# A change to a kernel

A Trainium2 kernel in raw Bass. Each change is traced through the code before it is run; then its result is given, and at the end why.

## The inputs

From the reference program:

~~~python
D_MODEL = 1024
BATCH = 1
SEQ = 256
DEPTH = 2
HEAD_DIM = 64
ROPE_DIM = HEAD_DIM // 4
ROPE_THETA = 500000.0
NORM_EPS = 1e-6
Q_BLOCK = 128
A_HEADS = D_MODEL // 128
A_WIDTH = A_HEADS * HEAD_DIM
A_PATTERNS = ((128, 1), (512, 4), (2048, 16))
B_WIDTH = D_MODEL - A_WIDTH
B_GROUP = 16
B_GROUPS = B_WIDTH // B_GROUP
B_STATE = 64
DT_MIN = 1e-3
DT_MAX = 1e-1
C_HEADS = D_MODEL // HEAD_DIM
C_NOPE = HEAD_DIM - ROPE_DIM
C_VDIM = HEAD_DIM
C_LATENT = D_MODEL // 4
IDX_HEADS = 8
IDX_DIM = 64
TOPK_MAX = 256
C_SPLITS = (C_HEADS * ROPE_DIM, C_HEADS * C_NOPE, C_LATENT, ROPE_DIM, IDX_HEADS * IDX_DIM, IDX_DIM)
C_IN = sum(C_SPLITS) + IDX_HEADS
FF_DENSE = ((8 * D_MODEL // 3 + 127) // 128) * 128
N_EXPERTS = 8
TOP_K_EXPERTS = 2
FF_EXPERT = 7 * D_MODEL // 2
kernel_name = 'hybrid_dilated_s5_dsa_moe_adaln'
~~~

The reference program's inputs, by name, type and shape:

~~~text
x: float32 [1, 256, 1024]
c: float32 [1, 1024]
w_ada: float32 [2, 1024, 6144]
b_ada: float32 [2, 6144]
g_mix: float32 [2, 1024]
g_ffn: float32 [2, 1024]
g_final: float32 [1024]
e_w_in: float32 [1, 1024, 2048]
e_w_out: float32 [1, 1024, 1024]
s5_a_re: float32 [1, 32, 64]
s5_a_im: float32 [1, 32, 64]
s5_log_dt: float32 [1, 32]
s5_b_re: float32 [1, 32, 64, 16]
s5_b_im: float32 [1, 32, 64, 16]
s5_c_re: float32 [1, 32, 16, 64]
s5_c_im: float32 [1, 32, 16, 64]
s5_d: float32 [1, 32, 16]
s5_w_glu: float32 [1, 512, 512]
s5_b_glu: float32 [1, 512]
ff_w_gate: float32 [1, 1024, 2816]
ff_w_up: float32 [1, 1024, 2816]
ff_w_down: float32 [1, 2816, 1024]
o_w_in: float32 [1, 1024, 1880]
o_w_out: float32 [1, 1024, 1024]
mla_g_kv: float32 [1, 256]
mla_w_uk: float32 [1, 256, 16, 48]
mla_w_uv: float32 [1, 256, 16, 64]
moe_w_router: float32 [1, 1024, 8]
moe_b_router: float32 [1, 8]
moe_w_gate: float32 [1, 8, 1024, 3584]
moe_w_up: float32 [1, 8, 1024, 3584]
moe_w_down: float32 [1, 8, 3584, 1024]
~~~

## The kernel

This version passes the check below. Parts that the changes do not touch are left out, as marked.

~~~python
import numpy as np
from contextlib import ExitStack
import concourse.bass as bass
from concourse import mybir
F32 = mybir.dt.float32
F32R = mybir.dt.float32r
U32 = mybir.dt.uint32
I32 = mybir.dt.int32
ALU = mybir.AluOpType
ACT = mybir.ActivationFunctionType
AX = mybir.AxisListType
P = 128
D = 1024
S = 256
NT = S // P
KD = D // P
# ... lines 17 to 30 left out
FF = 2816
FW = 512
FB = (FF + FW - 1) // FW
FL = FF - (FB - 1) * FW
# ... lines 35 to 40 left out
NCI = 4
NS0, NS1 = 5, 7
# ... lines 43 to 53 left out
C_ID, C_ONE, C_TRI = 0, P, 2 * P
# ... lines 55 to 96 left out
        self.eng, self.sem, self.n = eng, sem, 0
# ... lines 98 to 114 left out
def trunk(nc, A, out):
    ctx = ExitStack()
    with ctx:
        def sb(name, shape, dt=F32):
            return ctx.enter_context(nc.sbuf_tensor(name, shape, dt))
        def sem(name):
            return ctx.enter_context(nc.semaphore(name))
        cst = sb("cst", [P, NC])
        h = sb("h", [P, NT, D])
        gate_row = sb("gate_row", [P, 2, D])
        ring = sb("ring", [P, NS0, SLOT])
# ... lines 126 to 129 left out
        mod_b = sb("mod_b", [P, 2, KD])
# ... lines 131 to 141 left out
        y_rows = nc.dram_tensor("y_rows", (P + 2 * S, D), F32, kind="Internal").ap()
        hn_rows = nc.dram_tensor("hn_rows", (S, D), F32, kind="Internal").ap()
        AT_UT, AT_ADA, AT_WIDE, AT_WORK = 0, KD * S, KD * S + 6 * D, KD * S + 6 * D + 2 * SLOT
# ... lines 145 to 149 left out
        ada = at("ada", AT_ADA, [P, 6 * D])
        phase_buf = at("phase_buf", AT_WIDE, [P, 2, SLOT])
        work = at("work", AT_WORK, [P, WORK])
        ring_more = at("ring_more", AT_UT, [P, NS1 - NS0, SLOT])
        w_hi = at("w_hi", AT_WIDE, [P, NB, CHUNK], F32R)
        w_lo = at("w_lo", AT_WIDE + NB * CHUNK, [P, NB, CHUNK], F32R)
        ps = [ctx.enter_context(nc.psum_tensor(f"ps{i}", [P, 512], F32)) for i in range(8)]
        ident = cst[:, C_ID:C_ID + P]
# ... lines 158 to 182 left out
        hn = W0.take(NT, D)
        qk_tok = hn
# ... lines 185 to 192 left out
        WA = Region(ada, 6 * D)
# ... lines 194 to 228 left out
        x_in = sem("x_in")
# ... lines 230 to 234 left out
        bias_in = sem("bias_in")
        tables_in = sem("tables_in")
        dt_ready = sem("dt_ready")
        cs_ready = sem("cs_ready")
# ... lines 239 to 245 stand in the diff
        part_ready = sem("part_ready")
        gemv_steps, gemv_done = sem("gemv_steps"), sem("gemv_done")
        hi_ready, lo_ready, chunk_done = sem("hi_ready"), sem("lo_ready"), sem("chunk_done")
        dve_steps, act_steps, pool_steps = sem("dve_steps"), sem("act_steps"), sem("pool_steps")
        c_ready = sem("c_ready")
        mod_summed = sem("mod_summed")
        mod_ready = sem("mod_ready")
        gate_ready = sem("gate_ready")
        h_ready = sem("h_ready")
        rms_ready = sem("rms_ready")
        hn_ready = sem("hn_ready")
# ... lines 257 to 266 left out
        kn_ready = sem("kn_ready")
        v_ready = sem("v_ready")
        idxT_done = sem("idxT_done")
        idxT_ready = sem("idxT_ready")
# ... lines 271 to 277 stand in the diff
        member_ready = sem("member_ready")
        pos_done = sem("pos_done")
        sel_ready = sem("sel_ready")
        gather_done = sem("gather_done")
# ... lines 282 to 292 left out
        experts_done = sem("experts_done")
# ... lines 294 to 307 left out
        W1.take(2 * KD * S - NT * D)
        assert W1.at >= NT * D + 2 * KD * S
# ... lines 310 to 320 left out
        WA1 = Region(ada, 6 * D)
        qT1 = WA1.take(8, S)
        kT1 = WA1.take(8, S)
        v1 = WA1.take(NT, D)
# ... lines 325 to 328 left out
        W2 = Region(work, WORK, NT * D + 2 * KD * S)
# ... lines 330 to 334 left out
        W3 = Region(work, WORK, NT * D)
# ... lines 336 to 342 left out
        y_sb = W3.take(D)
        y_hi = at("y_hi", AT_WORK + W3.at, [P, D], F32R)
        y_lo = at("y_lo", AT_WORK + W3.at - D, [P, D], F32R)
        W3.take(D)
# ... lines 347 to 364 left out
        final_y = hn
# ... lines 366 to 368 left out
        fills = [0] * NS1
        users = {"weights": 0, "ada": 0, "gemv": 0, "split": 0}
        last = [None] * NS1
        def slot_ap(s):
            return ring[:, s, :] if s < NS0 else ring_more[:, s - NS0, :]
        def push(slot, pieces, user):
            before = last[slot]
            fills[slot] += 16 * len(pieces)
            chunks = users["split"]
            users[user] += NCI if user == "split" else 1
            last[slot] = (user, users[user])
            stream.append((slot, pieces, before))
            return slot, fills[slot], chunks
        def block_ap(slot, k, n):
            return slot_ap(slot)[:, 0:k * n].rearrange("p (k n) -> p k n", k=k)
        n_item = [0]
        def item(srcs, k, n, user):
            s = n_item[0] % NS0
# ... lines 387 to 390 left out
        def ada_item(layer, sec, half, user="ada"):
            a = sec * D + half * 512
            got = item(w_ada[layer, :, a:a + 512], KD, 512, user)
            ada_items.append((got, (layer * 6 + sec) * KD + half * 4))
# ... lines 395 to 397 left out
        for sec, half in HALVES[:4]:
# ... lines 399 to 402 left out
        for sec, half in HALVES[4:]:
            ada_item(0, sec, half)
        e_out = [item(A["e_w_out"][0, :, i * 512:(i + 1) * 512], KD, 512, "weights") for i in range(2)]
        def ff_pieces(kind, b, slot, n=FW):
            if kind in ("gate", "up"):
                return [(block_ap(slot, KD, n), kp(A["ff_w_" + kind][0])[:, :, bass.ds(b * FW, n)])]
            return [(block_ap(slot, n // P, D), kp(A["ff_w_down"][0, bass.ds(b * FW, n), :]))]
        FFK = ("gate", "down", "up")
        ff_slot = {k: (n_item[0] + j) % NS0 for k, j in (("gate", 0), ("up", 1), ("down", 3))}
# ... lines 412 to 422 left out
        for (sec, half), back in zip(HALVES1[2:8], (3, 1) * 3):
# ... lines 424 to 432 left out
        for k in FFK:
            fills[ff_slot[k]] += 16 * (FB - 1)
        users["split"] += CB * (FB - 1)
# ... lines 436 to 438 left out
        ff_last = ff_static(("down",), FB - 1, FL)
        NQI, NCK, NQ0, NQ1 = IH * HD, LAT + ROPE + HD + IH, 256 + 2 * NOPE, 7 * NOPE
        o_w_in = kp(A["o_w_in"][0])
        def o_item(n, *cols):
            s = n_item[0] % NS0
# ... lines 444 to 449 left out
        o_qi = o_item(NQI, (1296, NQI))
        o_ck = o_item(NCK, (1024, LAT + ROPE), (1808, HD + IH))
        o_q = [o_item(NQ0, (0, NQ0)), o_item(NQ1, (NQ0, NQ1)), o_item(NQ1, (NQ0 + NQ1, NQ1))]
        s = n_item[0] % NS0
# ... lines 454 to 458 left out
        for sec, half in HALVES1[8:]:
# ... lines 460 to 463 left out
        moe_order = [(n_item[0] + j) % NS0 for j in range(NS0)]
        moe_slot = lambda m: (moe_order + list(range(NS0, NS1)))[m % NS1]
# ... lines 466 to 468 left out
        for b in range(1, MB):
            moe_items += [("gate", b), ("up", b), ("down", b - 1)]
        moe_items += [("down", MB - 1)]
        NI = len(moe_items)
        assert NI % NS1 == 0
        PER = NI // NS1
        CE = NCI * NI
        moe_at = {it: i for i, it in enumerate(moe_items)}
        def ff_chunk_of(n):
            return lambda slot, c: (slot_ap(slot)[:, 2 * c * n:(2 * c + 2) * n], P)
        def ff_half_chunk(slot, c):
            return slot_ap(slot)[:, c * 512:(c + 1) * 512], P
        def moe_chunk(slot, c):
            return slot_ap(slot)[:, c * CHUNK:(c + 1) * CHUNK], P
        def y_slot_of(b):
            return slot_ap(moe_slot(NI - NS1))[:, b * D:(b + 1) * D]
        used = {"weights": weights_used, "ada": ada_done, "gemv": gemv_done, "split": lo_ready}
# ... lines 486 to 517 left out
        exp_ready = sem("exp_ready")
        rden_ready = sem("rden_ready")
        p_ready = sem("p_ready")
        pT_done = sem("pT_done")
# ... lines 522 to 534 stand in the diff
                slot, pieces, before = entry
                if before is not None:
                    sp.wait_ge(used[before[0]], before[1])
                for dst, src in pieces:
                    sp.dma_start(dst, src).then_inc(fill[slot], 16)
# ... lines 540 to 552 left out
            def ff_load(k, b, n=FW):
                pieces = ff_pieces("down", b - 1, ff_slot[k]) if k == "down" else ff_pieces(k, b, ff_slot[k], n)
                for dst, src in pieces:
                    sp.dma_start(dst, src).then_inc(fill[ff_slot[k]], 16)
# ... lines 557 to 559 left out
            mid_at = {(2 + i // 2, ("down", "up")[i % 2]): e for i, e in enumerate(static_mid)}
            for b in range(2, FB):
                for k in FFK:
                    sp.wait_ge(lo_ready, (b - 2) * CB + (ff_chunks1 + ff_chunk[k] + NCI))
                    ff_load(k, b, FW if b < FB - 1 else FL)
# ... lines 565 to 568 left out
            def moe_load(m, j, e):
                kind, b = moe_items[m]
                s = moe_slot(m)
                if kind == "down":
                    src = A["moe_w_down"][0, bass.ds(e, 1), b * 512 + j * 256:b * 512 + (j + 1) * 256, :]
                    dst = block_ap(s, 4, D)[:, 2 * j:2 * j + 2, :]
# ... lines 575 to 578 left out
            for m in range(NS0):
# ... lines 580 to 584 left out
            for m in range(NS0, NS1):
                for j in range(2):
                    moe_load(m, j, 0)
            def moe_wait(m, j, e):
                sp.wait_ge(lo_ready, e * CE + (moe_c0 + NCI * (m - NS1) + 2 * (j + 1)))
            with sp.Fori(0, E - 1) as e:
                for m in range(NS1, NI):
# ... lines 592 to 594 left out
                for m in range(NS1):
# ... lines 596 to 598 left out
            for m in range(NS1, NI):
# ... lines 600 to 602 left out
            m_back = NI - NS1
            y_slot = slot_ap(moe_slot(m_back)).rearrange("p (b d) -> p b d", d=D)
            moe_wait(m_back + NS1, 1, E - 1)
# ... lines 606 to 624 left out
        def _(pool):
# ... lines 626 to 689 left out
            pool.wait_ge(hn_ready, NT * 2)
# ... lines 691 to 694 left out
            pool.wait_ge(hn_ready, NT * 4)
            pool.dma_start(hn_rows.rearrange("(t p) d -> p t d", p=P), hn).then_inc(rows_stored, 16)
# ... lines 697 to 705 left out
            pool.wait_ge(h_ready, 12)
            pool.dma_start(gate_row[:, 0, :], A["g_final"].unsqueeze(0).broadcast_to([P, D])).then_inc(late_in, 16)
# ... lines 708 to 714 left out
        def _(pe):
            mm = nc.tensor.matmul
# ... lines 717 to 721 left out
            def mm3(o, xh, xl, wh, wl, start, stop):
                mm(o, xh, wh, start=start, stop=False)
                mm(o, xh, wl, start=False, stop=False)
                return mm(o, xl, wh, start=False, stop=stop)
            def tr(o, i):
                n = i.shape[0]
                return nc.tensor.transpose(o, i, ident[0:n, 0:n])
            def s5_transposes():
                pe.wait_ge(s5_pads, 8)
                for i, bank in enumerate((5, 6, 7, 4)):
                    if i == 3:
                        pe.wait_ge(mod_ready, 1)
                    pad = (b_pad, c_pad)[i // 2]
                    for t in range(4):
                        w = tr(ps[bank][:, t * P:(t + 1) * P], pad[:, i % 2, t, :])
                    w.then_inc(s5_padT, 1)
            def matvec(i, bank):
                (ap, got), row = ada_items[i]
                arrived(got)
                for k in range(KD):
                    j = 32 * (k % 4)
                    w = mm(ps[bank][j:j + 32, :], c_col[:, k:k + 1].broadcast_to([P, 32]), ap[:, k, :],
                           start=k < 4, stop=False, tile_position=(0, j))
                    if k == 0:
                        release(w)
                for q in range(4):
                    j = 32 * q
# ... lines 749 to 754 stand in the diff
                    w = mm(ps[bank][:, c + q:c + q + 1], part[:, q * P:(q + 1) * P], sel_col, start=True, stop=True)
                return w
            def gemv_columns(i, bank, c):
                row = ada_items[i][1]
                mm(ps[bank][:, c:c + 4], bias_rows[0:BROWS, :], ident[0:BROWS, row:row + 4], start=True, stop=False)
                for q in range(4):
                    w = mm(ps[bank][:, c + q:c + q + 1], parts1[:, i - 12, q * P:(q + 1) * P], ones[:, 0:1],
                           start=False, stop=q == 3)
                return w
            def gemv_gate(i, bank):
                pe.wait_ge(gemv_done, i - 11)
                row = ada_items[i][1]
                mm(ps[bank][:, :], ones, parts1[:, i - 12, :], start=True, stop=False)
                for q in range(4):
                    w = mm(ps[bank][:, q * P:(q + 1) * P], ident[0:BROWS, row + q:row + q + 1].broadcast_to([BROWS, P]),
                           bias_rows[0:BROWS, :], start=False, stop=q == 3)
                w.then_inc(mod_summed, 1)
            def gate_of(i, part, bank):
                pe.wait_ge(part_ready, i + 1)
                mm(ps[bank][:, :], sel_col.broadcast_to([P, P]), part, start=True, stop=True).then_inc(mod_summed, 1)
            def norm(n, t, base=0):
                pe.wait_ge(hn_ready, NT * n + t + 1)
                for k in range(KD):
                    w = tr(ps[base + 2 * t + k // 4][:, (k % 4) * P:(k % 4 + 1) * P], hn[:, t, k * P:(k + 1) * P])
                    if k % 4 == 3:
                        w.then_inc(hnT_done, 1)
            def norm_first():
                for t in range(NT):
                    pe.wait_ge(hn_ready, t + 1)
                    for k in range(KD):
                        c = (k % 2) * S + t * P
                        w = tr(ps[k // 2][:, c:c + P], hn[:, t, k * P:(k + 1) * P])
                        if t == NT - 1 and k % 2:
                            w.then_inc(hnT_done, 1)
            def arrived(got):
                pe.wait_ge(fill[got[0]], got[1])
            def scores_pair(n, qT_, kT_, pair, first=False):
                if not first:
                    pe.wait_ge(max_ready, n)
                for t in range(NT):
                    for i in range(2):
                        r = slice(HD * i, HD * i + HD)
                        w = mm(ps[i][:, KOFF[t]:KOFF[t] + KEYS[t]], qT_[r, pair, t * P:(t + 1) * P],
# ... lines 798 to 809 left out
            def weigh_pair(n, v, pair, cat0):
# ... lines 811 to 814 left out
                for cols, keys, tile_, first, last_ in ((slice(0, P), slice(0, P), 0, True, True),
                                                        (slice(P, S), slice(P, S), 0, True, False),
                                                        (slice(P, S), slice(S, KW), 1, False, True)):
                    for i in range(2):
                        hd = slice((2 * pair + i) * HD, (2 * pair + i + 1) * HD)
                        w = mm(o[HD * i:HD * i + HD, cols], v[:, tile_, hd], pT[:, (n + i) % 2, keys], start=first, stop=last_)
# ... lines 821 to 826 left out
            mm(ps[6][:, 0:G_S5], row_one, row_dt, start=True, stop=True).then_inc(dt_ready, 1)
# ... lines 828 to 839 left out
            columns_of(3, parts0[:, 3, :], 4, 12).then_inc(mod_summed, 1)
# ... lines 841 to 843 left out
            def s_proj(c):
# ... lines 845 to 847 left out
                for k in range(KD):
                    w = mm(ps[2 + c // 2][:, (c % 2) * S:(c % 2 + 1) * S], ap[:, k, c * P:(c + 1) * P], uT[:, k, :],
# ... lines 850 to 852 left out
            def qkv(s):
# ... lines 854 to 864 left out
                w = mm(ps[(0, 2, 0)[i] + t][:, :], uT[:, k, t * P:(t + 1) * P], ap[:, k, :], start=k == 0, stop=k == KD - 1)
# ... lines 866 to 870 left out
            def drive(j):
# ... lines 872 to 879 left out
                for i in range(2):
                    w = mm(ps[(6, 4, 5)[j % 3]][:, i * S:(i + 1) * S], s5_bT[r, i, j // 4, :], s_inT[r, j // 4, :], start=True,
# ... lines 882 to 928 left out
            def ada_step(i):
                part = parts_b[:, i % 2, :]
                if i < 4:
                    columns_of(4 + i, part, 7, 4 * i).then_inc(mod_summed, 1)
                else:
                    if i == 4:
                        pe.wait_ge(mod_ready, 2)
# ... lines 936 to 938 left out
            def glu():
# ... lines 940 to 942 left out
                for c in range(4):
                    for k in range(4):
                        w = mm(ps[6 + c // 2][:, (c % 2) * S:(c % 2 + 1) * S], ap[:, k, c * P:(c + 1) * P], s5_y[:, k, :],
# ... lines 946 to 966 left out
            def e_out_part(n, t, ks):
                ap, got = e_out[n]
                arrived(got)
                for k in ks:
                    w = mm(ps[2 * n + t][:, :], catT[:, k, t * P:(t + 1) * P], ap[:, k, :], start=k == 4, stop=k == 3)
# ... lines 972 to 989 left out
            norm(1, 0, 4)
            e_out_part(1, 1, (0, 1, 2, 3))
            pending[0] = 2
            def chunk_mm(q, c, outs, xh, xl, ks, rhs, n, first, final, signal=True):
                pe.wait_ge(lo_ready, q + 1)
# ... lines 995 to 998 left out
                w.then_inc(chunk_done, 1)
# ... lines 1000 to 1007 left out
            def rows_of(q, bank, n, t, norm_n):
                for c in range(NCI):
                    pe.wait_ge(lo_ready, q + c + 1)
                    if c % 2 == 0:
                        pe.wait_ge(x_ready, 4 * (norm_n - 1) + 2 * t + c // 2 + 1)
                    for j in range(2):
                        k = 2 * c + j
                        w = mm3(ps[bank][:, 0:n], xh(k, t), xl(k, t), halves(n)(w_hi, c, j), halves(n)(w_lo, c, j),
# ... lines 1016 to 1018 left out
                    if t == NT - 1:
                        w.then_inc(chunk_done, 1)
            def ff_T(u0, n=FW):
                for t in range(NT):
                    pe.wait_ge(mid_ready, u0 + t + 1)
                    for i in range(n // P):
                        w = tr(ps[2 + t][:, i * P:(i + 1) * P], mid[:, t, i * P:(i + 1) * P])
                    w.then_inc(midT_done, 1)
            def ff_down(q, u0, first):
                pe.wait_ge(midT_ready, u0 + 2)
                for c in range(NCI):
                    pe.wait_ge(lo_ready, q + c + 1)
                    for half in range(2):
                        a = half * 512
                        for t in range(NT):
                            w = mm3(ps[4 + 2 * t + half][:, :], mT_hi[:, t, c, :], mT_lo[:, t, c, :],
# ... lines 1035 to 1048 stand in the diff
                pe.wait_ge(silu_done, u0 + 2)
                rows(q, (0, 1), n, (0, 1))
                ff_T(u0)
                rows(q, (0, 1), n, (2, 3))
                ff_down(q + NCI, u0, first)
                rows(q + 2 * NCI, (2, 3), n, range(NCI))
            rows_of(ff_first["gate"][2], 0, FW, 0, 1)
            norm(1, 1, 4)
            rows_of(ff_first["gate"][2], 1, FW, 1, 1)
            rows(ff_first["up"][2], (2, 3), FW, range(NCI))
            ff_block(0, True)
            with pe.Fori(1, FB - 2) as i:
                ff_block(i, False)
# ... lines 1062 to 1082 stand in the diff
            pe.wait_ge(ckr_copied, 2)
            for t in range(NT):
                w = tr(ps[2][:, t * P:(t + 1) * P], k_iw[:, t, 0:2 * HD])
            w.then_inc(idxT_done, 1)
# ... lines 1087 to 1093 left out
            def logits(pr):
# ... lines 1095 to 1098 left out
                for t in range(NT):
                    for i in range(2):
                        r = slice(HD * i, HD * i + HD)
                        w = mm(ps[2 + i][:, KOFF[t]:KOFF[t] + KEYS[t]], qiT[r, pr, t * P:(t + 1) * P], kiT[r, 0:KEYS[t]],
# ... lines 1103 to 1124 left out
            for i in range(4):
                t, half = i // 2, i % 2
                for k in range(2):
                    w = mm(ps[4 + i][:, 0:384], ckvT[:, k, t * P:(t + 1) * P], uk_ap[:, k, half * 384:(half + 1) * 384],
# ... lines 1129 to 1133 left out
            for i in range(4):
                t, half = i // 2, i % 2
                for k in range(2):
                    w = mm(ps[i][:, :], ckvT[:, k, t * P:(t + 1) * P], uv_ap[:, k, half * 512:(half + 1) * 512],
# ... lines 1138 to 1155 left out
            def ada_step(i):
                part = parts2[:, i % 2, :]
                if i < 2:
                    columns_of(12 + i, part, 7, 4 * i).then_inc(mod_summed, 1)
                else:
                    if i == 2:
                        pe.wait_ge(mod_ready, 4)
# ... lines 1163 to 1180 left out
            pe.wait_ge(cat_ready, 12)
            def o_out_part(n, t):
                ap, got = o_out[n]
                arrived(got)
# ... lines 1185 to 1193 stand in the diff
                    w = mm(ps[4 + 2 * t][:, 0:E], uT[:, k, t * P:(t + 1) * P], w_r[:, k, :],
                           start=k == 0, stop=k == KD - 1)
                    release(w)
                return w
# ... lines 1198 to 1201 left out
            norm(3, 0)
# ... lines 1203 to 1206 left out
            keep_busy(9, 2)
            norm(3, 1)
            keep_busy(5, 0)
# ... lines 1210 to 1212 left out
            mm(ps[5][:, 0:E], tri, member(0), start=True, stop=True)
            mm(ps[5][:, E:2 * E], ones, member(0), start=True, stop=False)
            pe.wait_ge(member_ready, 2)
            mm(ps[5][:, E:2 * E], tri, member(1), start=False, stop=True).then_inc(pos_done, 1)
            mm(ps[4][:, 2 * E:3 * E], ones, member(0), start=True, stop=False)
            mm(ps[4][:, 2 * E:3 * E], ones, member(1), start=False, stop=True).then_inc(pos_done, 1)
            def gather(g, first=False):
                pe.wait_ge(sel_ready, g + 1)
                for bank in range(2):
                    for k in range(4):
                        o = ps[6 + bank][:, k * P:(k + 1) * P]
                        d = slice((4 * bank + k) * P, (4 * bank + k + 1) * P)
                        for t in range(NT):
                            w = mm(o, hn[:, t, d], sel[:, t, :], start=t == 0, stop=t == NT - 1)
                            if first and bank == 0 and k == 0 and t == 0:
# ... lines 1228 to 1232 left out
            def slot_tokens():
                for t in range(NT):
                    w = mm(ps[3][:, 0:3], sel[:, t, :], info[:, t, :], start=t == 0, stop=t == NT - 1)
# ... lines 1236 to 1238 left out
            UF = FB * NT
            def expert(job, g, gather_next, r=None):
# ... lines 1241 to 1244 left out
                def project(kind, b, bank):
                    for c in range(NCI):
                        if kind == "gate" and b == 0 and c % 2 == 0:
                            pe.wait_ge(e_ready, g * 2 + (c // 2 + 1))
                        chunk_mm(chunks(kind, b) + c, c, [ps[bank][:, :]], eh, el, (2 * c, 2 * c + 1), halves(512), 512,
# ... lines 1250 to 1255 left out
                def down(b, cs=range(NCI)):
                    pe.wait_ge(midT_ready, unit(b) + 1)
                    for c in cs:
                        pe.wait_ge(lo_ready, chunks("down", b) + (c + 1))
# ... lines 1260 to 1263 left out
                        w.then_inc(chunk_done, 1)
                for b in range(MB):
# ... lines 1266 to 1281 left out
                    if b and b < MB - 1:
                        down(b - 1)
# ... lines 1284 to 1287 left out
                    if b == 4 and gather_next:
                        pe.wait_ge(rows_gathered, g * 16 + 16)
                        for bank in range(2):
                            for k in range(4):
                                w = tr(ps[6 + bank][:, k * P:(k + 1) * P], x_e[:, 4 * bank + k, :])
                            w.then_inc(gather_done, 1)
                down(MB - 2, (0, 1))
                transposes(MB - 1)
                down(MB - 2, (2, 3))
                down(MB - 1)
            def scatter(t, banks):
                for half in range(2):
                    n = slice(half * 512, (half + 1) * 512)
                    mm(ps[banks[half]][:, :], selT[:, t * P:(t + 1) * P], y_hi[:, n], start=True, stop=False)
                    mm(ps[banks[half]][:, :], selT[:, t * P:(t + 1) * P], y_lo[:, n], start=False,
                       stop=True).then_inc(scatter_done, 1)
            keep_busy(3, 0)
            gather(0, True)
            keep_busy(8, 0)
# ... lines 1307 to 1324 left out
        def _(act):
# ... lines 1326 to 1331 left out
            act.dma_start(ident, A["consts"][:, C_ID:C_ID + P]).then_inc(ident_in, 16)
# ... lines 1333 to 1338 left out
            act.dma_start(h[:, :, :], x_tok).then_inc(x_in, 16)
# ... lines 1340 to 1371 left out
            def s5_weights():
                for i, (dst, scale) in enumerate(((s5_bT[:, 0], 1.0), (s5_bT[:, 1], 1.0), (s5_cT[:, 0], 1.0),
                                                  (s5_cT[:, 1], -1.0), (s5_cT[:, 2], -1.0))):
                    bank = ps[(5, 6, 7, 7, 4)[i]]
                    act.wait_ge(s5_padT, (1, 2, 3, 3, 4)[i])
                    fn(dst, bank[:, :].rearrange("p (t q) -> p t q", t=4), ACT.Copy, scale=scale).then_inc(s5_wT_ready, 1)
            def part_out(i, part, bank, summed=0):
                act.wait_ge(ada_done, i + 1)
                if summed:
                    act.wait_ge(mod_summed, summed)
                fn(part, ps[bank][:, :], ACT.Copy).then_inc(part_ready, 1)
            def gate_out(row, half, bank, summed):
                act.wait_ge(mod_summed, summed)
                fn(gate_row[:, row, half * 512:(half + 1) * 512], ps[bank][:, :], ACT.Copy).then_inc(gate_ready, 1)
            def rms(src, junk, width, t):
                step(fn(junk, src, ACT.Square, accum_out=stat[:, t:t + 1]))
                step.wait()
# ... lines 1389 to 1405 stand in the diff
                    act.wait_ge(hnT_done, k // 2 + 1)
                    fn(uT[:, k, :], ps[k // 2][:, (k % 2) * S:(k % 2 + 1) * S], ACT.Identity, scale=mod_a[:, 0, k:k + 1],
                       bias=mod_b[:, 0, k:k + 1]).then_inc(uT_ready, 1)
            def norm_out(n, t, base=0):
                m = n % 2
                act.wait_ge(mod_ready, n + 1)
                act.wait_ge(hnT_done, 4 * n + 2 * t + 1)
                for k in range(4):
                    fn(uT[:, k, t * P:(t + 1) * P], ps[base + 2 * t][:, k * P:(k + 1) * P], ACT.Identity,
                       scale=mod_a[:, m, k:k + 1], bias=mod_b[:, m, k:k + 1]).then_inc(uT_ready, 1)
            def norm_hi(n, t):
                norm_out(n, t, 4)
# ... lines 1418 to 1421 left out
            def high(q, c, src, n=P):
                if not isinstance(q, int) or q >= NB:
                    act.wait_ge(chunk_done, q + 1 - NB)
                w = w_hi[0:n, c, 0:src.free_size()]
                fn(w, src, ACT.Copy).then_inc(hi_ready, 1)
            def arrived(slot, value):
                act.wait_ge(fill[slot], value)
# ... lines 1429 to 1453 left out
            norm_stats(0)
# ... lines 1455 to 1473 left out
            for i, (dst, bank) in enumerate(((qT, 2), (qT, 3), (kT, 2), (kT, 3))):
                act.wait_ge(qkT_done, i + 1)
                fn(dst[:, 2 * (i % 2):2 * (i % 2) + 2, :], ps[bank][:, :].rearrange("p (c s) -> p c s", c=2),
# ... lines 1477 to 1481 left out
            th = lambda c: hn.rearrange("p t d -> p (t d)")[:, c * S:(c + 1) * S]
# ... lines 1483 to 1510 left out
            def item_high(q, slot, value, chunk, chunks=range(NCI)):
                arrived(slot, value)
                for c in chunks:
                    high(q + c, c, *chunk(slot, c))
            def moe_high(q, slot, value, chunks=range(NCI)):
                for c in chunks:
                    act.wait_ge(half_fill[slot][c // 2], value)
                    ap, n = moe_chunk(slot, c)
                    high(q + c, c, ap, n)
            def silus(u0, w=FW):
                for t in range(NT):
                    fn(mid[:, t, 0:w], ps[t][:, 0:w], ACT.Silu).then_inc(silu_done, 1)
            def midT_high(u0, w=FW):
                for t in range(NT):
                    act.wait_ge(midT_done, u0 + t + 1)
                    fn(mT_hi[:, t, 0:w // P, :], ps[2 + t][:, 0:w].rearrange("p (i t) -> p i t", t=P), ACT.Copy).then_inc(midT_hi_ready, 1)
            def ff_block(i, w=FW):
                q = i * CB + ff_chunks1
                v = lambda k: (ff_slot[k], i * 16 + (ff_fill1[k] + 16))
                item_high(q, *v("gate"), ff_chunk_of(w))
                midT_high(i * NT)
                item_high(q + NCI, *v("down"), moe_chunk)
                act.wait_ge(chunk_done, q + NCI)
                silus(i * NT + NT, w)
                item_high(q + 2 * NCI, *v("up"), ff_chunk_of(w))
            item_high(ff_first["gate"][2], *ff_first["gate"][:2], ff_chunk_of(FW))
            roots()
            for t in range(NT):
                act.wait_ge(h_ready, 2 * t + 2)
                rms(h[:, t, :], hn[:, t, :], D, t)
                norm_hi(1, t)
            item_high(ff_first["up"][2], *ff_first["up"][:2], ff_chunk_of(FW))
            act.wait_ge(chunk_done, NCI)
            silus(0)
# ... lines 1545 to 1554 stand in the diff
                item_high(q, slot, value, ff_chunk_of(n), chunks)
            def o_rows_done(it):
                act.wait_ge(chunk_done, it[1][2] + NCI)
            def relu(i):
                act.wait_ge(logit_done, i + 1)
                if i >= 2:
                    act.wait_ge(score_added, i - 1)
                fn(sm[:, i % 2, :], ps[2 + i % 2][:, 0:KW], ACT.Relu, scale=SC).then_inc(relu_ready, 1)
            def q_out(i, banks, a, h0, n):
# ... lines 1564 to 1571 stand in the diff
            o_rows_done(o_qi)
            for t in range(NT):
                fn(q_i[:, t, :, ROPE:], heads(ps[t][:, :], 8)[:, :, ROPE:], ACT.Copy).then_inc(qi_copied, 1)
            o_high(o_q[0])
# ... lines 1576 to 1580 left out
            for t in range(NT):
                rms(ckr[:, t, 0:LAT], flat_uT[:, 3 * KW + t * LAT:3 * KW + (t + 1) * LAT], LAT, t)
            o_high(o_q[1], (0, 1))
            q_out(0, (4, 5), 256, 0, 2)
            o_high(o_q[1], (2,))
# ... lines 1586 to 1588 left out
            o_high(o_q[1], (3,))
            o_high(o_q[2], (0,))
            relu(0)
            relu(1)
            o_high(o_q[2], (1, 2))
            relu(2)
            relu(3)
            o_high(o_q[2], (3,))
# ... lines 1597 to 1639 left out
            for t in range(NT):
                act.wait_ge(h_ready, 8 + 2 * t + 2)
                rms(h[:, t, :], hn[:, t, :], D, t)
                norm_out(3, t)
# ... lines 1644 to 1647 left out
            UF = FB * NT
            def slots_in(g, halves_=(0, 1)):
                for i in halves_:
                    act.wait_ge(gather_done, g * 2 + (i + 1))
                    for k in range(4 * i, 4 * i + 4):
                        w = fn(x_e[:, k, :], ps[6 + i][:, (k % 4) * P:(k % 4 + 1) * P], ACT.Identity, scale=mod_a[:, 1, k:k + 1],
                               bias=mod_b[:, 1, k:k + 1])
# ... lines 1655 to 1659 left out
            def expert(job, g, gather_next, gate_made=False, r=None):
                def convert(kind, b, cs=range(NCI)):
                    m = moe_at[kind, b]
                    moe_high(job * CE + (moe_c0 + NCI * m), moe_slot(m), job * (16 * PER) + 16 * (m // NS1 + 1), cs)
                def silu_of(b):
                    act.wait_ge(chunk_done, job * CE + (moe_c0 + NCI * (moe_at["gate", b] + 1)))
# ... lines 1666 to 1670 left out
                for b in range(MB):
# ... lines 1672 to 1685 left out
                    if b:
                        midT_high_of(b - 1)
                        convert("down", b - 1, (0, 1))
# ... lines 1689 to 1691 left out
                        convert("down", b - 1, (2, 3))
                convert("down", MB - 1, (0,))
                midT_high_of(MB - 1)
                convert("down", MB - 1, (1,))
                if gather_next:
                    act.wait_ge(chunk_done, job * CE + (moe_c0 + NCI * (moe_at["up", MB - 1] + 1)))
                    slots_high(g + 1)
                convert("down", MB - 1, (2, 3))
# ... lines 1700 to 1722 left out
            norm_stats(4)
        @block.vector
        def _(dve):
# ... lines 1726 to 1730 left out
                step.wait()
            V.memset(row_one, 1.0)
            V.memset(eps[:, :], EPS).then_inc(eps_ready, 1)
            def columns(i, layer, summed, bank):
# ... lines 1735 to 1742 stand in the diff
                dve.wait_ge(hi_ready, q + 1)
                f = src.free_size()
                V.tensor_tensor(w_lo[0:n, c, 0:f], src, w_hi[0:n, c, 0:f].bitcast(F32), ALU.subtract).then_inc(lo_ready, 1)
            def item_low(q, slot, chunk, chunks=range(NCI)):
                for c in chunks:
                    low(q + c, c, *chunk(slot, c))
# ... lines 1749 to 1751 left out
            def norm_scale(n, t, count):
                chained(rstd(t, count))
                V.tensor_scalar(hn[:, t, :], h[:, t, :], stat[:, 4 + t:5 + t], None, ALU.mult).then_inc(hn_ready, 1)
            def norm_first_out():
                for k in (2, 3, 6, 7):
                    dve.wait_ge(hnT_done, k // 2 + 1)
                    V.tensor_scalar(uT[:, k, :], ps[k // 2][:, (k % 2) * S:(k % 2 + 1) * S], mod_a[:, 0, k:k + 1],
                                    mod_b[:, 0, k:k + 1], ALU.mult, ALU.add).then_inc(uT_ready, 1)
            def norm_out(n, t, base=0):
                m = n % 2
                dve.wait_ge(hnT_done, 4 * n + 2 * t + 2)
                for k in range(4, KD):
                    V.tensor_scalar(uT[:, k, t * P:(t + 1) * P], ps[base + 2 * t + 1][:, (k - 4) * P:(k - 3) * P],
# ... lines 1765 to 1770 stand in the diff
                    V.tensor_tensor(x_lo[:, ks, ts], uT[:, ks, ts], x_hi[:, ks, ts].bitcast(F32), ALU.subtract).then_inc(x_ready, 1)
            def rope(dst, src, t, n, sem_):
                x1, x2 = src[:, :, 0:HALF], src[:, :, HALF:ROPE]
                a, b = rope_buf[:, 0, 0:n, :], rope_buf[:, 1, 0:n, :]
# ... lines 1775 to 1816 left out
            def residual(t, gates, m, banks, base=None):
                dve.wait_ge(gate_ready, gates)
                for n in range(2):
                    if base is not None:
                        dve.wait_ge(mix_out_done, base + 2 * t + n + 1)
                    y = ps[banks[n]][:, :]
                    chained(V.tensor_tensor(y, y, gate_row[:, m, n * 512:(n + 1) * 512], ALU.mult))
                    x = h[:, t, n * 512:(n + 1) * 512]
                    V.tensor_tensor(x, x, y, ALU.add).then_inc(h_ready, 1)
# ... lines 1826 to 1845 left out
            def level(n):
# ... lines 1847 to 1856 left out
                if n == NLEV - 1:
                    columns(0, 0, 1, 4)
                    dve.wait_ge(mod_ready, 1)
# ... lines 1860 to 1886 left out
            for t in range(NT):
                norm_scale(0, t, t + 1)
# ... lines 1889 to 1933 left out
            for pair in range(A_HEADS // 2):
# ... lines 1935 to 1940 left out
                for c in ((), (0, 1), (2, 3), ())[pair]:
                    t = hn.rearrange("p t d -> p (t d)")[:, c * S:(c + 1) * S]
# ... lines 1943 to 1948 left out
            item_low(ff_first["gate"][2], ff_first["gate"][0], ff_chunk_of(FW))
            for t in range(NT):
                residual(t, 4, 0, (t, 2 + t), 0)
                dve.wait_ge(h_ready, 2 * t + 2)
                norm_scale(1, t, 3 + t)
                dve.wait_ge(mod_ready, 2)
                norm_split(1, t)
            item_low(ff_first["up"][2], ff_first["up"][0], ff_chunk_of(FW))
            def mids(u0, q, w=FW):
                dve.wait_ge(chunk_done, q)
                for t in range(NT):
                    dve.wait_ge(silu_done, u0 + t + 1)
                    V.tensor_tensor(mid[:, t, 0:w], mid[:, t, 0:w], ps[2 + t][:, 0:w], ALU.mult).then_inc(mid_ready, 1)
            def midT_low(u0, w=FW):
                for t in range(NT):
                    dve.wait_ge(midT_hi_ready, u0 + t + 1)
                    V.tensor_tensor(mT_lo[:, t, 0:w // P, :], ps[2 + t][:, 0:w].rearrange("p (i t) -> p i t", t=P),
                                    mT_hi[:, t, 0:w // P, :].bitcast(F32), ALU.subtract).then_inc(midT_ready, 1)
            def gemv(i, k):
                (ap, got), _ = ada_items[i]
                acc = parts1[:, i - 12, :]
                if k == 0:
                    dve.wait_ge(fill[got[0]], got[1])
# ... lines 1972 to 1979 left out
            def ff_block(i, w=FW, gemvs=True):
                q = i * CB + ff_chunks1
                a = 12 + 2 * i
                def split(kind, c, *steps):
                    item_low(q + FFK.index(kind) * NCI, ff_slot[kind], moe_chunk if kind == "down" else ff_chunk_of(w), (c,))
# ... lines 1985 to 1993 left out
                for c in range(NCI):
                    split("down", c, (a, 4 + c))
                for c in range(NCI):
                    split("up", c, (a + 1, 2 * c), (a + 1, 2 * c + 1))
# ... lines 1998 to 2007 stand in the diff
            def k_index(t):
                kk = k_iw[:, t, :]
                a = LAT + ROPE
# ... lines 2011 to 2031 left out
            def add_score(i):
                dve.wait_ge(relu_ready, i + 1)
                dve.wait_ge(ki_ready, 2)
                for t in range(NT):
                    c = slice(KOFF[t], KOFF[t] + KEYS[t])
                    wi = k_iw[:, t, 2 * HD + i:2 * HD + i + 1]
                    if i == 0:
                        w = V.tensor_scalar(score[:, c], sm[:, 0, c], wi, None, ALU.mult)
                    else:
# ... lines 2041 to 2056 stand in the diff
            q_index(1)
            o_low(o_q[0], (1, 2, 3))
            dve.wait_ge(ckr_copied, 2)
            for t in range(NT):
                k_index(t)
            o_low(o_q[1], (0, 1))
# ... lines 2063 to 2065 left out
            o_low(o_q[1], (2,))
            dve.wait_ge(idxT_done, 1)
            V.tensor_copy(kiT[:, :], ps[2][:, 0:S]).then_inc(idxT_ready, 1)
            o_low(o_q[1], (3,))
            q_rope(0)
            o_low(o_q[2], (0,))
# ... lines 2072 to 2074 left out
            o_low(o_q[2], (1, 2))
            add_score(2)
            add_score(3)
            o_low(o_q[2], (3,))
# ... lines 2079 to 2094 left out
            for pair in range(C_HEADS // 2):
# ... lines 2096 to 2101 left out
                if pair == 3:
                    dve.wait_ge(mod_summed, 14)
                    V.scalar_tensor_tensor(mod_a[:, 1, :], ps[7][:, 0:KD], 1.0, g_col[:, 3, :], ALU.add,
                                           ALU.mult).then_inc(mod_ready, 1)
            for t in range(NT):
                residual(t, 6, 0, (4 + t, 6 + t), 4)
                dve.wait_ge(h_ready, 8 + 2 * t + 2)
                norm_scale(3, t, 9 + t)
                dve.wait_ge(mod_ready, 4)
                norm_out(3, t)
# ... lines 2112 to 2166 left out
            UF = FB * NT
# ... lines 2168 to 2191 left out
            def expert(job, e_next, g, gather_next, gate_made=False, r=None):
# ... lines 2193 to 2195 left out
                def mids_of(b):
                    dve.wait_ge(chunk_done, job * CE + (moe_c0 + NCI * (moe_at["up", b] + 1)))
                    dve.wait_ge(silu_done, job * MB + (UF + b + 1))
                    V.tensor_tensor(mid_e[:, :], mid_e[:, :], ps[1][:, :], ALU.mult).then_inc(mid_ready, 1)
                def midT_low_of(b):
                    dve.wait_ge(midT_hi_ready, job * MB + (UF + b + 1))
                    V.tensor_tensor(eT_lo[:, b % 2, :, :], ps[2][:, :].rearrange("p (i t) -> p i t", i=4),
                                    eT_hi[:, b % 2, :, :].bitcast(F32), ALU.subtract).then_inc(midT_ready, 1)
# ... lines 2204 to 2248 left out
            def y_out(job, half, to_rows, r=None):
                dve.wait_ge(chunk_done, job * CE + moe_c0)
# ... lines 2251 to 2259 left out
            def scattered(r, t, half, bank):
# ... lines 2261 to 2263 left out
                V.tensor_tensor(y, y, ps[bank][:, :], ALU.add).then_inc(scatter_added, 1)
# ... lines 2265 to 2292 left out
            for t in range(NT):
# ... lines 2294 to 2296 left out
                V.memset(stat[:, 31:32], 0.0).then_inc(experts_done, 1)
# ... lines 2298 to 2323 left out
~~~

## The check

Each version is built for the chip and then run in the instruction-level simulator with its race detector on. The run must end, and the outputs must be finite and agree with the reference within bounds. A version can fail by a data race, a semaphore race, a deadlock, NaN or inf, wrong values, a read of memory that it has not written, or a refusal by the build. The simulator fills memory that was never written with NaN and refuses most reads of bytes that still belong to an earlier tile.

## Change 1, to the kernel above

~~~diff
--- before.py
+++ after.py
@@ -239,7 +239,10 @@
         powers_ready = sem("powers_ready")
         f_ready = sem("f_ready")
         late_in = sem("late_in")
-        fill = [sem(f"slot{i}_filled") for i in range(NS1)]
+        down_rows = sem("down_rows")
+        shift_summed = sem("shift_summed")
+        shift_ready = sem("shift_ready")
+        fill = [sem(f"slot{i}_filled") for i in range(NS0)]
         half_fill = [[sem(f"slot{i}_half{j}_filled") for j in range(2)] for i in range(NS1)]
         weights_used = sem("weights_used")
         ada_done = sem("ada_done")
@@ -271,7 +274,6 @@
         logit_done = sem("logit_done")
         relu_ready = sem("relu_ready")
         score_added = sem("score_added")
-        mask_ready = sem("mask_ready")
         router_done = sem("router_done")
         gap_ready = sem("gap_ready")
         gap_exp = sem("gap_exp")
@@ -522,13 +524,10 @@
         pT_ready = sem("pT_ready")
         o_done = sem("o_done")
         cat_ready = sem("cat_ready")
-        gate_done = sem("gate_done")
         silu_done = sem("silu_done")
-        up_done = sem("up_done")
         mid_ready = sem("mid_ready")
         midT_done = sem("midT_done")
         midT_ready = sem("midT_ready")
-        down_done = sem("down_done")
         @block.sync
         def _(sp):
             def load(entry):
@@ -749,6 +748,9 @@
                     w = mm(ps[bank][j:j + 32, q * P:(q + 1) * P], ident[0:BROWS, row + q:row + q + 1].broadcast_to([BROWS, 32]),
                            bias_rows[0:BROWS, :], start=False, stop=True, tile_position=(0, j))
                 w.then_inc(ada_done, 1)
+            def keep_busy(n, bank):
+                for _ in range(n):
+                    mm(ps[bank][:, 0:P], ident, ident, start=True, stop=True)
             def columns_of(i, part, bank, c):
                 pe.wait_ge(part_ready, i + 1)
                 for q in range(4):
@@ -1035,14 +1037,17 @@
                                     w_hi[:, c, a:a + 512], w_lo[:, c, a:a + 512], first and c == 0, False)
                     w.then_inc(chunk_done, 1)
             def ff_down_last(q, u0):
-                pe.wait_ge(midT_ready, u0 + 2)
-                for c in range(NCI):
-                    i, half = c // 2, c % 2
-                    pe.wait_ge(lo_ready, q + c + 1)
-                    for t in range(NT):
+                for t in range(NT):
+                    pe.wait_ge(midT_ready, u0 + t + 1)
+                    for c in range(NCI):
+                        i, half = c // 2, c % 2
+                        pe.wait_ge(lo_ready, q + c + 1)
                         w = mm3(ps[4 + 2 * t + half][:, :], mT_hi[:, t, i, :], mT_lo[:, t, i, :],
                                 w_hi[:, c, 0:512], w_lo[:, c, 0:512], False, i == 1)
-                    w.then_inc(chunk_done, 1)
+                        if t == NT - 1:
+                            w.then_inc(chunk_done, 1)
+                    if t == 0:
+                        w.then_inc(down_rows, 1)
             def ff_block(i, first, n=FW):
                 q = i * CB + ff_chunks1
                 u0 = i * NT
@@ -1062,21 +1067,25 @@
             ff_block(FB - 2, False, FL)
             pe.wait_ge(silu_done, FB * NT)
             gemv_gate(16, 0)
+            ff_T((FB - 1) * NT, FL)
             gemv_gate(17, 1)
-            ff_T((FB - 1) * NT, FL)
             ff_down_last(ff_last["down"][2], (FB - 1) * NT)
             pe.wait_ge(gemv_done, 8)
-            for i in range(4):
-                gemv_columns(12 + i, 2, 4 * i)
-            gemv_columns(18, 2, 16)
-            gemv_columns(19, 2, 20).then_inc(mod_summed, 1)
+            gemv_columns(12, 2, 0)
+            gemv_columns(13, 2, 4)
+            keep_busy(6, 3)
+            gemv_columns(14, 2, 8)
+            gemv_columns(15, 2, 12).then_inc(mod_summed, 1)
             norm(2, 0, 4)
+            gemv_columns(18, 3, 256)
             norm(2, 1, 4)
+            keep_busy(4, 3)
+            gemv_columns(19, 3, 260).then_inc(shift_summed, 1)
             o_rows = lambda it, banks, chunks=range(NCI): rows(it[1][2], banks, it[0], chunks)
             pe.wait_ge(gate_ready, 6)
             for t in range(NT):
                 rows_of(o_qi[1][2], t, NQI, t, 2)
-            pe.wait_ge(mod_ready, 3)
+            pe.wait_ge(shift_ready, 1)
             o_rows(o_ck, (2, 3))
             o_rows(o_q[0], (4, 5))
             pe.wait_ge(ki_ready, 2)
@@ -1185,9 +1194,6 @@
                 for k in range(KD):
                     w = mm(ps[4 + 2 * n + t][:, :], ctxT[:, k, t * P:(t + 1) * P], ap[:, k, :], start=k == 0, stop=k == KD - 1)
                 w.then_inc(mix_out_done, 1)
-            def keep_busy(n, bank):
-                for _ in range(n):
-                    mm(ps[bank][:, 0:P], ident, ident, start=True, stop=True)
             def router(t):
                 pe.wait_ge(uT_ready, 40 + KD * (t + 1))
                 for k in range(KD):
@@ -1389,17 +1395,19 @@
                 fn(stat[:, 2 + t:3 + t], stat[:, t:t + 1], ACT.Sqrt, bias=eps[:, 0:1], scale=1.0 / width).then_inc(rms_ready, 1)
             def roots():
                 fn(stat[:, 30:31], eps[:, 0:1], ACT.Sqrt)
+            def norm_stat(n, t):
+                if n == 0:
+                    act.wait_ge(x_in, 16)
+                elif n < 4:
+                    act.wait_ge(h_ready, 4 * (n - 1) + 2 * t + 2)
+                else:
+                    act.wait_ge(experts_done, t + 1)
+                if n:
+                    act.wait_ge(hn_ready, NT * n - NT + t + 1)
+                rms(h[:, t, :], hn[:, t, :], D, t)
             def norm_stats(n):
                 for t in range(NT):
-                    if n == 0:
-                        act.wait_ge(x_in, 16)
-                    elif n < 4:
-                        act.wait_ge(h_ready, 4 * (n - 1) + 2 * t + 2)
-                    else:
-                        act.wait_ge(experts_done, t + 1)
-                    if n:
-                        act.wait_ge(hn_ready, NT * n - NT + t + 1)
-                    rms(h[:, t, :], hn[:, t, :], D, t)
+                    norm_stat(n, t)
             def norm_first_out():
                 act.wait_ge(mod_ready, 1)
                 for k in (0, 1, 4, 5):
@@ -1545,10 +1553,10 @@
             with act.Fori(0, FB - 2) as i:
                 ff_block(i)
             ff_block(FB - 2, FL)
+            item_high(ff_last["down"][2], *ff_last["down"][:2], ff_half_chunk)
             gate_out(0, 0, 0, 10)
+            midT_high((FB - 1) * NT, FL)
             gate_out(0, 1, 1, 11)
-            midT_high((FB - 1) * NT, FL)
-            item_high(ff_last["down"][2], *ff_last["down"][:2], ff_half_chunk)
             roots()
             def o_high(it, chunks=range(NCI)):
                 n, (slot, value, q) = it
@@ -1564,8 +1572,11 @@
                 o_rows_done(o_q[i])
                 for t in range(NT):
                     fn(q_tok[:, t, h0:h0 + n, ROPE:], heads(ps[banks[t]][:, a:a + n * NOPE], n), ACT.Copy).then_inc(q_copied, 1)
-            o_high(o_qi)
-            norm_stats(2)
+            o_high(o_qi, (0, 1))
+            norm_stat(2, 0)
+            o_high(o_qi, (2,))
+            norm_stat(2, 1)
+            o_high(o_qi, (3,))
             for t in range(NT):
                 norm_hi(2, t)
             o_high(o_ck)
@@ -1735,8 +1746,6 @@
                 dve.wait_ge(mod_summed, summed)
                 m = ps[bank][:, 0:2 * KD].rearrange("p (a k) -> p a k", a=2)
                 step(V.tensor_copy(mod_b[:, i, :], m[:, 0, :]))
-                if (i, layer) == (0, 1):
-                    step(V.tensor_copy(mod_b[:, 1, :], ps[bank][:, 2 * KD:3 * KD]))
                 V.scalar_tensor_tensor(mod_a[:, i, :], m[:, 1, :], 1.0, g_col[:, 2 * i + layer, :], ALU.add,
                                        ALU.mult).then_inc(mod_ready, 1)
             def low(q, c, src, n=P):
@@ -1765,6 +1774,8 @@
                                     mod_a[:, m, k:k + 1], mod_b[:, m, k:k + 1], ALU.mult, ALU.add).then_inc(uT_ready, 1)
             def norm_split(n, t):
                 norm_out(n, t, 4)
+                x_low(n, t)
+            def x_low(n, t):
                 for half in range(2):
                     dve.wait_ge(x_hi_ready, 4 * (n - 1) + 2 * t + half + 1)
                     ks, ts = slice(4 * half, 4 * half + 4), slice(t * P, (t + 1) * P)
@@ -1998,10 +2009,10 @@
             for i in range(FB - 2):
                 ff_block(i)
             ff_block(FB - 2, FL, False)
+            item_low(ff_last["down"][2], ff_last["down"][0], ff_half_chunk, (0, 1, 2))
             mids((FB - 1) * NT, ff_last["down"][2], FL)
+            item_low(ff_last["down"][2], ff_last["down"][0], ff_half_chunk, (3,))
             midT_low((FB - 1) * NT, FL)
-            item_low(ff_last["down"][2], ff_last["down"][0], ff_half_chunk)
-            dve.wait_ge(chunk_done, ff_last["down"][2] + NCI)
             def o_low(it, chunks=range(NCI)):
                 n, (slot, _, q) = it
                 item_low(q, slot, ff_chunk_of(n), chunks)
@@ -2041,16 +2052,26 @@
                         w = V.scalar_tensor_tensor(score[:, c], sm[:, i % 2, c], wi, score[:, c], ALU.mult, ALU.add)
                 w.then_inc(score_added, 1)
                 dve.wait_ge(score_added, i + 1)
-            o_low(o_qi)
-            for t in range(NT):
-                residual(t, 4, 1, (4 + 2 * t, 5 + 2 * t))
-            for t in range(NT):
-                dve.wait_ge(h_ready, 4 + 2 * t + 2)
-                norm_scale(2, t, 5 + t)
+            dve.wait_ge(down_rows, 1)
+            residual(0, 4, 1, (4, 5))
+            dve.wait_ge(chunk_done, ff_last["down"][2] + NCI)
+            residual(1, 4, 1, (6, 7))
+            dve.wait_ge(h_ready, 6)
+            norm_scale(2, 0, 5)
+            o_low(o_qi, (0,))
             columns(0, 1, 12, 2)
+            dve.wait_ge(h_ready, 8)
+            norm_scale(2, 1, 6)
             dve.wait_ge(mod_ready, 3)
-            for t in range(NT):
-                norm_split(2, t)
+            norm_out(2, 0, 4)
+            o_low(o_qi, (1,))
+            x_low(2, 0)
+            o_low(o_qi, (2,))
+            norm_out(2, 1, 4)
+            o_low(o_qi, (3,))
+            x_low(2, 1)
+            dve.wait_ge(shift_summed, 1)
+            V.tensor_copy(mod_b[:, 1, :], ps[3][:, 256:256 + KD]).then_inc(shift_ready, 1)
             o_low(o_ck)
             q_index(0)
             o_low(o_q[0], (0,))
~~~

### Trace

1. Hunks in order.
- Semaphores: adds `down_rows`, `shift_summed`, `shift_ready`; `fill` shrinks from 7 to 5; drops `mask_ready`, `gate_done`, `up_done`, `down_done`.
- PE: `keep_busy` moves up. `ff_down_last` puts t outside c and adds `down_rows`.
- PE tail: `gemv_gate(17, 1)` goes after `ff_T`. Items 12 to 15 stay in bank 2, while 18 and 19 go to bank 3 columns 256 to 263. `keep_busy` fills bank 3, and the `mod_ready` 3 wait becomes `shift_ready` 1.
- ACT: `norm_stat` is split out. The last down chunks are converted before the gates, and `o_high(o_qi)` is interleaved with the statistics.
- DVE: `columns` loses its second copy, and `x_low` is split from `norm_split`. The last down lows, residuals, norm 2 and `o_low(o_qi)` are interleaved, and a shift copy is added.

2. Does any printed line index `fill[5]` or `fill[6]`? `item`, `o_item` and `ff_slot` all take `% NS0`. Slots 5 and 6 belong to the MoE, whose converter waits `half_fill[slot][c // 2]`. No printed line waits on a removed semaphore; the left-out lines cannot be checked.

3. `ff_down_last`, with FL = 2816 - 2560 = 256, so i is 0 or 1.
- t=0: c=0 to bank 4 (i 0), c=1 to bank 5 (i 0), c=2 to bank 4 (i 1, stop), c=3 to bank 5 (i 1, stop). `down_rows` rises on the last matmul.
- t=1: the same into banks 6 and 7, with `chunk_done` +1 after each c.
- Each bank gets the same products as before. `start` is False throughout, so the sums continue, and nothing else writes banks 4 to 7 in between.
- `chunk_done` rises four times, each after both readers of that chunk, so the reuse wait in `high` stays sound.

4. Can `residual(0, 4, 1, (4, 5))` collide with PE? The Trainium skill's PSUM page forbids two engines on one bank and quadrant at once, and the tensor-engine page states that matmuls finish in program order. `dve.wait_ge(down_rows, 1)` therefore covers every t=0 matmul, and PE is then in banks 6 and 7. `residual(1)` comes after `chunk_done` q+4. Neither overlaps.

5. Banks 2 and 3 after the transposes. `ff_T` writes `ps[2 + t]` after `mid_ready`, so the multiply has finished reading. ACT and then DVE read them for the hi and lo parts. PE waits `midT_ready` u0+1 and u0+2 inside the down loop, and each DVE increment follows `midT_hi_ready`. By the time of `gemv_columns(12, 2, 0)` and `keep_busy(6, 3)` both readers are finished.
Bank 1: `gemv_gate(17, 1)` comes after `silu_done` FB*NT. `gate_out` waits 11, and PE's next write to banks 0 and 1 waits `gate_ready` 6.

6. Does `keep_busy(4, 3)` spoil item 18? It writes columns 0 to 127 with start=True, which clears bits over the bank but not data. Item 18's group at 256 to 259 is already complete. Item 19 opens with its own start over 260 to 263 and accumulates before any other start in that bank. DVE reads `ps[3][:, 256:256 + KD]`, eight columns, exactly these.

7. `mod_summed` values: gate 16 gives 10, gate 17 gives 11, item 15 gives 12. `columns(0, 1, 12, 2)` reads bank 2 columns 0 to 15, all written before 12. PE next writes banks 2 and 3 in `o_rows(o_ck, (2, 3))`, after `shift_ready` 1. DVE itself passed `mod_ready` 3 before the shift copy, so `shift_ready` also covers the bank 2 reads. The dropped `mod_ready` wait leaves no hole.

8. Is `mod_b[:, 1, :]` valid for its readers? Norm 2 has m = 0, so it does not read it. The readers in norm 1 finished before DVE's `x_hi_ready` waits. Norm 3 waits on `hnT_done` from PE, which has passed `shift_ready`, so both ACT and DVE see the new value.

9. `h_ready` was 4: `residual(0)` gives 6, `residual(1)` gives 8. `norm_stat(2, 0)` waits 4+0+2 = 6 and `norm_stat(2, 1)` waits 8. `norm_scale(2, 0, 5)` waits `rms_ready` 5 and the next waits 6; the ACT order produces exactly those. PE's `norm(2, 0, 4)` waits `hn_ready` 5, raised after DVE waited `h_ready` 6, so banks 4 and 5 are free. `norm(2, 1, 4)` waits 6, raised after `h_ready` 8, which frees banks 6 and 7.

10. Deadlock walk.
- ACT: down highs need the `up` chunks done, and PE reaches them with no new wait. Gate 0 needs PE's `gemv_gate(16)`, which precedes `ff_T`. `midT_high` needs `ff_T`, which needs `mids`.
- DVE: lows 0 to 2 need only ACT's highs, then `mids`, low 3 and `midT_low`. PE then does the down loop; its c=3 wait is met before `midT_ready` can be.
- ACT `o_high` 0 and 1 need `chunk_done` q+2, which the t=1 pass gives. `norm_stat(2, 0)` then needs `residual(0)`, which waits only on t=0.
- DVE `o_low` 0 needs high 0, already issued. `norm_scale(2, 1)` needs `norm_stat(2, 1)`, after high 2, which needs q+3. Highs all precede `norm_hi(2, 0)`, so lows 1 and 2 cannot block.
- PE's item 19 needs only `hn_ready` 6 beforehand, and DVE's shift copy follows `x_low(2, 1)`, which needs no `shift_ready`. No cycle appears.

11. Could the split `norm_out` and `x_low` confuse `uT_ready` or `x_hi_ready`? DVE order is norm_out 0, x_low 0 (which waits `x_hi_ready` 5 and 6), norm_out 1, x_low 1. The interleaved lows touch only `w_lo`, so the relative order matches `norm_split`. Chunk order 0, 1, 2, 3 holds for both `hi_ready` and `lo_ready`.

12. Buffers used longer or written sooner. `parts1` is read for items 18 and 19 after norm 2's writes to `hn`, `uT`, `x_hi` and `x_lo` may begin. It holds 8×512 = 4096 words, too large for `uT` or `hn` (2048 each), and x is live through the feed-forward while `parts1` fills. Later writes such as `q_i` follow PE's o_qi matmuls, after item 19. `hn[:, 0]` becomes ACT's junk while `mT_hi` t=1 is still read; the placement of `mT_hi` is in left-out lines and cannot be closed from print.

13. Operands: the shift copy is one PSUM input to SBUF on VectorE, and `keep_busy` is a 128 by 128 fp32 matmul in one bank. Both are legal.

14. Weighing: no printed line gives a fault. The riskiest new access is `residual(0, ...)` on banks 4 and 5 during PE's t=1 pass, closed by `dve.wait_ge(down_rows, 1)`. What is left is an unseen overlay of `mT_hi`, `mT_lo` or `parts1`. The forecast is a pass.

Verdict before the run: it passes the check (chance of passing: 85 in 100).

### Result

The version passed the check. It also gave the right result on a Trainium2 chip.

## Why change 1 passed

A near version failed with a data race:

~~~text
PsumBankConflict: PSUM bank conflict (core 0): DVE READ(ps2) and the earlier PE WRITE(ps2) both use PSUM bank 2, partitions 0-31, and nothing orders them: the earlier instruction is PE instruction #1467 and engine DVE is only synchronized with PE instructions through #1454.
Prior Instruction I-2553 :  PE Matmult out=[dt.float32@ps2_set+19:[[512, 128], [1, 1]]] in=[dt.float32@cst_set+128:[[2213, 128], [1, 1]], dt.float32@ada_50_set+3456:[[6144, 128], [1, 128]]] start_tensor_calc=False stop_tensor_calc=True tile_size=(128, 128) tile_position=(0, 0) 
[cut]
~~~

From that version to this one:

~~~diff
--- before.py
+++ after.py
@@ -1078,8 +1078,8 @@
             gemv_columns(15, 2, 12).then_inc(mod_summed, 1)
             norm(2, 0, 4)
-            gemv_columns(18, 2, 16)
+            gemv_columns(18, 3, 256)
             norm(2, 1, 4)
             keep_busy(4, 3)
-            gemv_columns(19, 2, 20).then_inc(shift_summed, 1)
+            gemv_columns(19, 3, 260).then_inc(shift_summed, 1)
             o_rows = lambda it, banks, chunks=range(NCI): rows(it[1][2], banks, it[0], chunks)
             pe.wait_ge(gate_ready, 6)
@@ -2072,5 +2072,5 @@
             x_low(2, 1)
             dve.wait_ge(shift_summed, 1)
-            V.tensor_copy(mod_b[:, 1, :], ps[2][:, 2 * KD:3 * KD]).then_inc(shift_ready, 1)
+            V.tensor_copy(mod_b[:, 1, :], ps[3][:, 256:256 + KD]).then_inc(shift_ready, 1)
             o_low(o_ck)
             q_index(0)
~~~

The place most easily broken is PSUM bank 2. `gemv_columns(15, 2, 12).then_inc(mod_summed, 1)` raises `mod_summed` to 12, and `columns(0, 1, 12, 2)` on DVE then reads bank 2, columns 0 to 15. That read stands after `norm_scale(2, 0, 5)`, whose `hn_ready` 5 is all that `norm(2, 0, 4)` needs. PE can therefore reach item 18 while DVE is still reading.

In the near version item 18 wrote columns 16 to 19 of that same bank. The message shows it: output `ps2_set+19` with `stop_tensor_calc=True` is the q = 3 matmul of `gemv_columns(18, 2, 16)`. Its input offset 3456 = 6·512 + 3·128 fits `parts1[:, 6]`. The DVE read is likely one in `columns`; the message does not name it. Disjoint columns do not help: the PSUM page forbids two engines on one bank and quadrant at once.

Here `gemv_columns(18, 3, 256)` goes to bank 3. Its earlier readers finished before PE passed `midT_ready`, and the shift copy reads it after `shift_summed` 1. PE's next write to bank 2 is `o_rows(o_ck, (2, 3))`, behind `pe.wait_ge(shift_ready, 1)`, which follows `columns` on DVE.

The trace in hindsight. The forecast was right. Step 7 decided it: after item 15, PE leaves bank 2 alone until `shift_ready` 1. Its words "PE next writes banks 2 and 3 in `o_rows(o_ck, (2, 3))`" are false for bank 3: `gemv_columns(18, 3, 256)`, `keep_busy(4, 3)` and `gemv_columns(19, 3, 260)` write it first. Steps 5 and 6 cover those writes. Step 14 ranked banks 4 and 5 as riskiest, while the near version broke in bank 2. Step 12 left the overlay of `mT_hi` under `hn` open on left-out lines; the pass reports no race there. Step 2 also rested partly on left-out lines, and the pass settles that too.

To carry over. When matmuls are moved past the increment that releases a PSUM bank to another engine, check that they use a bank which that engine is not reading, since disjoint columns of one bank still conflict.
